# A change to a kernel

A Trainium2 kernel in raw Bass. Each change is traced through the code before it is run; then its result is given, and at the end why.

## The inputs

From the reference program:

~~~python
D_MODEL = 1024
BATCH = 1
SEQ = 256
DEPTH = 2
ATTN_WIDTH = D_MODEL // 2
HEAD_DIM = 64
N_ATTN_HEADS = ATTN_WIDTH // HEAD_DIM
DILATED_PATTERNS = ((128, 1), (512, 4), (2048, 16))
REL_BUCKETS = 32
REL_MAX_DISTANCE = 1024
SSM_WIDTH = D_MODEL - ATTN_WIDTH
SSM_GROUP = 16
SSM_GROUPS = SSM_WIDTH // SSM_GROUP
SSM_STATE = 64
STEP_MIN = 1e-3
STEP_MAX = 1e-1
PEER_HEADS = 8
PEER_KEYS = 128
PEER_EXPERTS = PEER_KEYS * PEER_KEYS
PEER_QUERY_DIM = 128
PEER_TOPK = 16
PEER_CHUNK = 128
EPS = 1e-6
NEG_INF = -1e30
kernel_name = "hybrid_dilated_attn_s5_peer_encoder"
_drawn_inputs = setup_inputs
def setup_inputs(seed: int = 0) -> dict:
    key = jax.random.key(seed)
    ks = jax.random.split(key, 24)
    f32 = jnp.float32
    def nrm(k, shape, scale):
        return jax.random.normal(k, shape, f32) * scale
    mix_in = 3 * ATTN_WIDTH + SSM_WIDTH
    ssm_shape = (DEPTH, 2, SSM_GROUPS, SSM_STATE)
    return {
        "x": nrm(ks[0], (BATCH, SEQ, D_MODEL), 1.0),
        "w_in": nrm(ks[1], (DEPTH, D_MODEL, mix_in), D_MODEL ** -0.5),
        "w_out": nrm(ks[2], (DEPTH, D_MODEL, D_MODEL), D_MODEL ** -0.5),
        "rel_bias": nrm(ks[3], (REL_BUCKETS, N_ATTN_HEADS), 0.5),
        "g_attn": 1.0 + nrm(ks[4], (DEPTH, ATTN_WIDTH), 0.05),
        "g_ssm": 1.0 + nrm(ks[5], (DEPTH, SSM_WIDTH), 0.05),
        "norm_mix": 1.0 + nrm(ks[6], (DEPTH, D_MODEL), 0.05),
        "norm_ffn": 1.0 + nrm(ks[7], (DEPTH, D_MODEL), 0.05),
        "lam_re": -0.5 + nrm(ks[8], ssm_shape, 0.01),
        "lam_im": math.pi * jnp.arange(SSM_STATE, dtype=f32) + nrm(ks[9], ssm_shape, 0.01),
        "log_step": jax.random.uniform(ks[10], (DEPTH, 2, SSM_GROUPS), f32,
                                       minval=math.log(STEP_MIN), maxval=math.log(STEP_MAX)),
        "b_re": nrm(ks[11], (DEPTH, 2, SSM_GROUPS, SSM_STATE, SSM_GROUP), (2 * SSM_GROUP) ** -0.5),
        "b_im": nrm(ks[12], (DEPTH, 2, SSM_GROUPS, SSM_STATE, SSM_GROUP), (2 * SSM_GROUP) ** -0.5),
        "c_re": nrm(ks[13], (DEPTH, 2, SSM_GROUPS, SSM_GROUP, SSM_STATE), (2 * SSM_STATE) ** -0.5),
        "c_im": nrm(ks[14], (DEPTH, 2, SSM_GROUPS, SSM_GROUP, SSM_STATE), (2 * SSM_STATE) ** -0.5),
        "d_skip": nrm(ks[15], (DEPTH, SSM_WIDTH), 1.0),
        "w_glu": nrm(ks[16], (DEPTH, SSM_WIDTH, 2 * SSM_WIDTH), SSM_WIDTH ** -0.5),
        "w_query": nrm(ks[17], (DEPTH, D_MODEL, PEER_HEADS * PEER_QUERY_DIM), D_MODEL ** -0.5),
        "sub_keys": nrm(ks[18], (DEPTH, 2, PEER_HEADS, PEER_KEYS, PEER_QUERY_DIM // 2),
                         (PEER_QUERY_DIM // 2) ** -0.5),
        "expert_u": nrm(ks[19], (DEPTH, PEER_EXPERTS, D_MODEL), D_MODEL ** -0.5),
        "expert_v": nrm(ks[20], (DEPTH, PEER_EXPERTS, D_MODEL), PEER_HEADS ** -0.5),
        "norm_final": 1.0 + nrm(ks[21], (D_MODEL,), 0.05),
    }
def setup_inputs(seed=0):
    import zlib
    import numpy as np
    out = dict(_drawn_inputs(seed))
    spreads = {}
    factors = {}
    for name, (base, spread) in spreads.items():
        noise = np.random.default_rng([zlib.crc32(name.encode()), seed]).standard_normal(out[name].shape)
        drawn = base * np.exp(spread * noise) if base else spread * noise
        out[name] = __import__('jax').numpy.asarray(drawn.astype(out[name].dtype))
    for name, factor in factors.items():
        out[name] = (out[name] * factor).astype(out[name].dtype)
    return out
~~~

## The kernel

This version passes the check below. Parts that the changes do not touch are left out, as marked.

~~~python
import concourse.bass as bass
from concourse import mybir
from contextlib import ExitStack
F32 = mybir.dt.float32
F32R = mybir.dt.float32r
U32 = mybir.dt.uint32
ALU = mybir.AluOpType
ACT = mybir.ActivationFunctionType
AX = mybir.AxisListType
P = 128
D = 1024
S = 256
DEPTH = 2
AW = 512
HD = 64
NH = 8
NQ = 4
DC = D // P
TT = S // P
NT = 8
PAIRS = NT // 2
PH = 8
PK = 128
TOPK = 16
EPS = 1e-6
ROUND = 12582912.0
GRID14 = 768.0
TWO_PI_A = 6.28125
TWO_PI_B = 0.0019353071795864769
INV_TWO_PI = 0.15915494309189535
TWO_PI_BELOW = 6.28318501
HALF_PI = 1.5707963267948966
LOWEST = -3.0e38
NCONST = 3 * P + 32
TOEP = 2 * S
HEAD_UPS = 6
EARLY = HEAD_UPS * PH
AHEAD = 8
HOT = 4
SLOTS = 6
BATCHES = 4
N_BATCH = S // HOT
EARLY_LD = EARLY // 4
U_LD = EARLY // 4 + (PK - EARLY) // 2
# ... lines 45 to 50 stand in the diff
def second_count(t):
    return sum((u % 8 in BY_DVE) == (t % 8 in BY_DVE) for u in range(t + 1))
SECONDS = (second_count(N_BATCH - 1), N_BATCH - second_count(N_BATCH - 1))
V_LD = EARLY_LD + (PK - EARLY) // 2
WIDE_AT = EARLY + AHEAD
WIDE = PK - WIDE_AT
WIDE_AHEAD = 4
assert HOT * BATCHES * PK == 2 * D
assert EARLY % 8 == 0 and AHEAD == 2 * WIDE_AHEAD and (WIDE - WIDE_AHEAD) % 4 == 0
def encoder(nc, x, w_in, w_out, w_glu, w_query, keys, expert_u, expert_v, rel_bias, gains,
            norm_final, ssm_par, ssm_b, ssm_c, consts, bucket_rows, out):
    ctx = ExitStack()
    with ctx:
        def sb(name, shape, dt=F32):
            return ctx.enter_context(nc.sbuf_tensor(name, shape, dt))
        def sem(name):
            return ctx.enter_context(nc.semaphore(name))
        cst = sb("cst", [P, NCONST])
        ident, antiident, iota = cst[:, 0:P], cst[:, P:2 * P], cst[:, 2 * P:3 * P]
        steps_ab = cst[:, 3 * P:3 * P + 32]
        iota16 = cst[:, 2 * P:2 * P + TOPK]
        gain = sb("gain", [P, 28])
        g_mix, g_ffn, g_cat, d_skip = gain[:, 0:8], gain[:, 8:16], gain[:, 16:24], gain[:, 24:28]
        tiny = sb("tiny", [P, 4])
        eps_c, half_pi_c, one_c = tiny[:, 0:1], tiny[:, 1:2], tiny[:, 2:3]
        apart = sb("apart", [P, HOT, PK])
        fence = sb("fence", [P, 5])
        side = sb("side", [P, 3 * 2 * NT * 32])
        sel_T = side[:, 0:3 * S].rearrange("p (k t) -> p k t", k=3)
        h_hl = sb("h_hl", [P, 2, DC, S], F32R)
        u_hl = [sb(f"u_hl{i}", [P, 2, DC, P], F32R) for i in range(2)]
        v_hl = [sb(f"v_hl{i}", [P, 2, D], F32R) for i in range(2)]
        w_hl = [sb(f"w_hl{i}", [P, 2, S], F32R) for i in range(2)]
        u_raw = [sb(f"u_raw{i}", [P, DC, P]) for i in range(2)]
        v_raw_all = sb("v_raw", [P, 2 * D])
        v_raw = [v_raw_all[:, i * D:(i + 1) * D] for i in range(2)]
        u_all = v_raw_all[:, :].rearrange("p (q r t) -> p q r t", q=NQ, r=2)
        act_w = sb("act_w", [P, 2, S])
        hot1 = [v_raw[b // 2][:, b % 2 * HOT * PK:(b % 2 + 1) * HOT * PK].rearrange("p (j n) -> p j n", j=HOT)
                for b in range(BATCHES)]
        hot1_pair = [v_raw[i].rearrange("p (j n) -> p j n", j=2 * HOT) for i in range(2)]
        hot2 = [rows.rearrange("p r t -> p (r t)").rearrange("p (j n) -> p j n", j=HOT)
                for rows in (w_hl[0][:, :, :], w_hl[1][:, :, :], act_w[:, :, :])]
        hot2.append(side[:, 3 * S:3 * S + HOT * PK].rearrange("p (j n) -> p j n", j=HOT))
        early_hl = [u_hl[0][:, :, :, :], u_hl[1][:, :, :, :]] + [
            v_hl[i][:, :, :].rearrange("p r (k n) -> p r k n", k=DC) for i in range(2)]
        iota_ps_cols = slice(S, S + PK)
        h_raw = v_hl[1][:, :, :].rearrange("p r n -> p (r n)").bitcast(F32).rearrange("p (k t) -> p k t", k=DC)
        early_raw = [u_raw[i][:, :, :].rearrange("p k n -> p (k n)") for i in range(2)] + v_raw
        arena = sb("arena", [P, PK * S])
        gates = arena[:, :].rearrange("p (c t) -> p c t", t=S)
        at = [0]
        def take(words):
            at[0] += words
            assert at[0] <= PK * S
            return arena[:, at[0] - words:at[0]]
        xs_f = take(TT * D)
# ... lines 108 to 163 left out
        assert big + DC * D + TT * D >= EARLY * S
# ... lines 165 to 201 left out
        ps = ctx.enter_context(nc.psum_tensor("ps", [P, 8, 512], F32))
# ... lines 203 to 284 left out
        s_gmul = sem("s_gmul")
        s_gates = sem("s_gates")
        s_u_ld = [sem(f"s_u_ld{i}") for i in range(2)]
        s_v_ld = [sem(f"s_v_ld{i}") for i in range(2)]
        s_vu_ld = [sem(f"s_vu_ld{i}") for i in range(2)]
        s_uv_ld = [sem(f"s_uv_ld{i}") for i in range(2)]
        s_u_hi = sem("s_u_hi")
        s_v_hi = sem("s_v_hi")
        s_u_lo = sem("s_u_lo")
        s_v_lo = sem("s_v_lo")
        s_u_mm = sem("s_u_mm")
# ... lines 296 to 299 left out
        s_wt = sem("s_wt")
# ... lines 301 to 310 left out
        def _(sp):
# ... lines 312 to 353 left out
            def layer(l, more):
                sp.wait_ge(s_layer, 1 + l)
                with sp.Fori(0, NQ - 1) as q:
# ... lines 357 to 377 left out
                def first_u(k):
                    sp.dma_start(early_raw[k], expert_u[bass.ds(l * PK + k, 1), :, :]
# ... lines 380 to 398 left out
                def next_v(c, s):
                    sp.wait_ge(s_v_lo, l * PK + c - 1)
                    load_v(l, c, v_raw[s], s_v_ld[s])
                def early_v(c, k):
                    load_v(l, c, early_raw[k], s_vu_ld[k] if k < 2 else s_v_ld[k - 2])
                def early_u(c, k):
                    sp.dma_start(early_raw[k], expert_u[bass.ds(l * PK + c, 1), :, :]
# ... lines 406 to 414 left out
                with sp.Fori(0, PH // 2 - 1) as hp:
# ... lines 416 to 419 left out
                for c in range(EARLY, EARLY + FREE_AHEAD + 2):
                    sp.wait_ge(s_u_lo, l * SPLIT + c - (3 if c < EARLY + 2 else 1))
                    load_u(l, c, c % 2)
                    if c == EARLY + 1:
                        sp.wait_ge(s_u_mm, 2 + l * PK + EARLY)
                        sp.dma_start(h_raw, hT).then_inc(s_hraw, 16)
                for c in range(EARLY + FREE_AHEAD + 2, EARLY + AHEAD):
                    sp.wait_ge(s_u_mm, 2 + l * PK + c - 1)
                    load_u(l, c, c % 2)
                for s in range(2):
                    sp.wait_ge(s_u_mm, 2 + l * PK + EARLY + AHEAD - 1 + s)
                    early_v(s, s)
                sp.wait_ge(s_hot_free, 4 + (l + 1) * N_BATCH)
                early_v(2, 2)
                early_v(3, 3)
                with sp.Fori(0, EARLY // 4 - 1) as i:
                    for k in range(4):
                        sp.wait_ge(s_v_lo, l * PK + i * 4 + k + 1)
                        early_v(i * 4 + k + 4, k)
                for s in range(2):
                    sp.wait_ge(s_v_lo, l * PK + EARLY - 3 + s)
                    load_u(l, EARLY + AHEAD + s, s)
                for s in range(2):
                    next_v(EARLY + s, s)
                sp.wait_ge(s_wt, l * PK + PAR_READ)
                load_par(l + 1 if more else l)
                for j in range(8):
                    next_v(EARLY + j + 2, j % 2)
                    if j % 2:
                        next_u(WIDE_AT + 2 + j // 2, j // 2 % 2)
                    if j == 0:
                        sp.wait_ge(s_wt, l * PK + EARLY)
# ... lines 452 to 463 left out
                with sp.Fori(0, (WIDE - WIDE_AHEAD - 2) // 2 - 1) as i:
# ... lines 465 to 471 left out
            with sp.Fori(0, DEPTH - 1) as l:
# ... lines 473 to 480 left out
        def _(pe):
# ... lines 482 to 495 left out
            with pe.Fori(0, DEPTH) as l:
# ... lines 497 to 696 left out
                def up(c, hl, bank, o):
# ... lines 698 to 703 left out
                    m.then_inc(s_u_mm, 1)
                def up_wide(c, hl, bank):
# ... lines 706 to 715 left out
                    high(DC - 1).then_inc(s_u_mm, 1)
# ... lines 717 to 719 left out
                def raw_chunk(n):
                    j, k = divmod(n, DC)
                    j += FREE_AHEAD
                    if k == 0:
                        pe.wait_ge(s_u_ld[j % 2], 16 * (l * U_LD + EARLY_LD + j // 2 + 1))
                        if j == FREE_AHEAD:
                            pe.wait_ge(s_hraw, 16 * (l + 1))
                        if j == 4:
                            pe.wait_ge(s_gelu, 2 + l * PK + EARLY)
# ... lines 729 to 731 left out
                    if k == DC - 1:
                        m.then_inc(s_u_mm, 1)
                def up_ahead(c, j, hl):
                    up(c, hl, AHEAD_BANK[j], AHEAD_HALF[j] * S)
                def down(c, s, first=False, last=False):
                    n = l * PK + c
                    pe.wait_ge(s_v_lo, n + 1)
                    pe.wait_ge(s_wt, n + 1)
                    terms = ((0, 0), (0, 1), (1, 0))
                    for a in range(TT):
                        for j, (wp, vp) in enumerate(terms):
                            for half in range(2):
                                m = pe.matmul(ps[:, 2 * a + half, :], w_hl[s][:, wp, a * P:(a + 1) * P],
                                              v_hl[s][:, vp, half * 512:(half + 1) * 512],
                                              start=(first and j == 0), stop=(last and j == 2))
                    m.then_inc(s_v_mm, 1)
                def query(h, s, nth):
                    pe.wait_ge(s_wq[s], 32 * (l * (PH // 2) + nth + 1))
                    for k in range(DC):
                        m = pe.matmul(ps[:, 6, 0:S], wq_slot[s][:, k, :], hT[:, k, :],
                                      start=(k == 0), stop=(k == DC - 1))
                    m.then_inc(s_q, 1)
                def head_scores(h, s):
                    ih = l * PH + h
                    pe.wait_ge(s_qh, ih + 1)
                    pe.wait_ge(s_sc_sb, 1 + ih)
                    for half in range(2):
                        for a in range(TT):
                            m = pe.matmul(ps[:, half, a * PK:(a + 1) * PK],
                                          qh[half * 64:half * 64 + 64, a * P:(a + 1) * P],
                                          key_slot[half * 64:half * 64 + 64, s, :], start=True, stop=True)
                    m.then_inc(s_sc, 1)
                def head(h, s, following, nth):
                    for j in range(HEAD_UPS):
                        up_early(h * HEAD_UPS + j, (s * HEAD_UPS + j) % 4)
                        if following and j == 2:
                            query(h + 1, 1 - s, nth)
                        if following and j == 4:
                            head_scores(h + 1, 1 - s)
                first_query(1)
                pe.wait_ge(s_hlo, TT * (l + 1))
                head_scores(0, 0)
                with pe.Fori(0, PH // 2 - 1) as hp:
                    head(hp * 2, 0, True, hp)
                    head(hp * 2 + 1, 1, True, hp + 1)
                head(PH - 2, 0, True, PH // 2 - 1)
                head(PH - 1, 1, False, 0)
                up_ahead(EARLY, 0, early_hl[0])
                up_ahead(EARLY + 1, 1, early_hl[1])
                pe.wait_ge(s_sel, l + 1)
                for k in range(3):
                    for a in range(TT):
                        m = pe.transpose(ps[:, 2 + k // 2, (k % 2) * S + a * P:(k % 2) * S + (a + 1) * P],
                                         sel[:, k, a, :, :].rearrange("p h j -> p (h j)"), ident)
                m.then_inc(s_seltr, 1)
                up_ahead(EARLY + 2, 2, early_hl[2])
                pe.wait_ge(s_selT, l + 1)
                for chunk in range(CHUNKS_FIRST):
                    raw_chunk(chunk)
                chunk = CHUNKS_FIRST
                for t in range(N_BATCH):
                    b, batch = t % BATCHES, l * N_BATCH + t
                    pe.wait_ge(s_gates, batch + 2)
                    pe.wait_ge(s_gated, batch + 1)
                    by = 0 if t % 8 in BY_DVE else 1
                    pe.wait_ge(s_hot2[by], l * SECONDS[by] + second_count(t))
                    for j in range(HOT):
                        m = pe.matmul(ps[:, t % GATE_BANKS, j * P:(j + 1) * P], hot2[t % BATCHES][:, j, :].bitcast(F32),
                                      hot1[b][:, j, :], start=True, stop=True)
                    m.then_inc(s_hot_free, 1)
                    if t % 3 < 2 and chunk < RAW * DC:
                        raw_chunk(chunk)
                        chunk += 1
                assert chunk == RAW * DC
                down(0, 0, first=True)
                down(1, 1)
                with pe.Fori(0, EARLY // 2 - 1) as i:
                    for s in range(2):
                        down(i * 2 + s + 2, s)
                for j in range(AHEAD):
                    c = EARLY + j
                    down(c, j % 2)
                    if j % 2:
                        pe.wait_ge(s_gelu, 2 + l * PK + c + 1)
                        up_wide(WIDE_AT + j // 2, early_hl[j // 2 % 2], AHEAD_BANK[j])
                with pe.Fori(0, (WIDE - WIDE_AHEAD) // 4) as i:
                    for j in range(4):
                        c = i * 4 + j + WIDE_AT
                        down(c, j % 2)
                        pe.wait_ge(s_pre_late, l * WIDE + i * 4 + j + 1)
                        up_wide(c + WIDE_AHEAD, early_hl[j % 2], AHEAD_BANK[2 * j])
                for c in range(PK - WIDE_AHEAD, PK):
                    down(c, c % 2, last=(c == PK - 1))
        @block.scalar
        def _(act):
            AHEAD_BANK = (6, 6, 7, 7, 4, 4, 5, 5)
            AHEAD_HALF = (0, 1, 0, 1, 0, 1, 0, 1)
            def fenced(func=ACT.Copy):
                act.activation(fence[0:1, 0:1], fence[0:1, 1:2], func)
            def table_of(func):
                act.drain()
                act.activation(fence[0:1, 0:1], fence[0:1, 1:2], func)
            def step_sizes(l):
                act.wait_ge(s_par, 16 * (l + 1))
                act.activation(sm[:, 0, :], par[:, 2, :], ACT.Exp).then_inc(s_p1, 1)
            def step_powers(l):
                act.wait_ge(s_p2, l + 1)
                act.activation(sm[:, 3, :], sm[:, 2, :], ACT.Exp)
                act.activation(sm[:, 9, :], sm[:, 7, :], ACT.Sin, scale=TWO_PI_BELOW)
                act.activation(sm[:, 8, :], sm[:, 7, :], ACT.Abs)
                act.drain()
                act.activation(sm[:, 10, :], sm[:, 8, :], ACT.Sin, scale=-TWO_PI_BELOW, bias=half_pi_c)\
                    .then_inc(s_p3, 1)
            act.wait_ge(s_memset, 1)
            step_sizes(0)
            step_powers(0)
            act.wait_ge(s_toep_mm, 1)
            act.activation(toep_sb, ps[0:NH, 0, :], ACT.Copy).then_inc(s_toep_sb, 1)
            act.wait_ge(s_toep_sb, 1)
            act.dma_start(toep_d.ap(), toep_sb).then_inc(s_toep_d, 16)
            def squares(src, n, j, scratch):
                return act.activation(scratch[:, 0:n], src, ACT.Square, accum_out=stat[:, j:j + 1])
            with act.Fori(0, DEPTH) as l:
                table_of(ACT.Sqrt)
                for a in range(TT):
                    act.wait_ge(s_xsum, l * TT + a + 1)
                    act.wait_ge(s_xin, 16 * (a + 1))
                    squares(xs[:, a, :], D, a, turn_f)
                    act.drain()
                    act.activation(stat[:, 2 + a:3 + a], stat[:, a:a + 1], ACT.Sqrt, bias=eps_c,
                                   scale=1.0 / D).then_inc(s_rms, 1)
                table_of(ACT.Sin)
                def angles(g):
# ... lines 865 to 871 left out
                def copy_u(q):
# ... lines 873 to 875 left out
                    for r, src in enumerate((ps[:, 1, S:2 * S], ps[:, 1, S:2 * S][:, ::-1])):
                        m = act.activation(u_all[:, q, r, :], src, ACT.Copy)
                    m.then_inc(s_u_sb, 1)
                def copy_qk(q):
                    act.wait_ge(s_proj, 3 + 3 * (l * NQ + q) + 2)
                    act.activation(qT, ps[:, 1, 0:S], ACT.Copy, scale=HD ** -0.5)
                    act.activation(kT, ps[:, 1, S:2 * S], ACT.Copy).then_inc(s_qk_sb, 1)
                def copy_v(q):
                    act.wait_ge(s_proj, 3 + 3 * (l * NQ + q) + 3)
                    act.wait_ge(s_pv, 1 + l * NQ + q)
                    act.activation(v_sb, ps[:, 1, 0:S].rearrange("p (a n) -> p a n", a=TT), ACT.Copy)\
# ... lines 887 to 894 left out
                def copy_probs(q, head):
                    act.wait_ge(s_ptr, 1 + (l * NQ + q) * 2 + head + 1)
                    act.activation(pT, ps[:, SCORE_BANK[head], :].rearrange("p (s a n) -> p s a n", s=2, a=TT), ACT.Copy)\
# ... lines 898 to 948 left out
                def high_u(c, s, nth):
                    act.wait_ge(s_u_ld[s], 16 * (l * U_LD + nth + 1))
                    act.wait_ge(s_u_mm, 2 + l * PK + c - 1)
                    act.activation(u_hl[s][:, 0, :, :], u_raw[s][:, :, :], ACT.Copy).then_inc(s_u_hi, 1)
                def high_early(c, k, nth, free=True):
                    if k < 2:
                        act.wait_ge(s_u_ld[k], 16 * (l * U_LD + nth + 1))
                    else:
                        act.wait_ge(s_uv_ld[k - 2], 16 * (l * EARLY_LD + nth + 1))
                    if free:
                        act.wait_ge(s_u_mm, 2 + l * PK + c - 3)
                    act.activation(early_hl[k][:, 0, :, :], early_raw[k].rearrange("p (k n) -> p k n", k=DC),
                                   ACT.Copy).then_inc(s_u_hi, 1)
                def high_ahead(j):
                    act.wait_ge(s_u_ld[j % 2], 16 * (l * U_LD + EARLY_LD + j // 2 + 1))
                    act.wait_ge(s_u_mm, 2 + l * PK + EARLY + j - 3)
                    act.activation(early_hl[j % 4][:, 0, :, :], u_raw[j % 2][:, :, :], ACT.Copy).then_inc(s_u_hi, 1)
                act.wait_ge(s_u_mm, 2 + l * PK)
                high_early(0, 0, 0, False)
                high_early(1, 1, 0, False)
                table_of(ACT.Sqrt)
                for a in range(TT):
                    act.wait_ge(s_x1, TT * l + a + 1)
                    squares(xs[:, a, :], D, a, probs_f)
                    act.drain()
                    act.activation(stat[:, 2 + a:3 + a], stat[:, a:a + 1], ACT.Sqrt, bias=eps_c,
                                   scale=1.0 / D).then_inc(s_rms, 1)
                    act.wait_ge(s_hT, (2 * l + 1) * 4 + 2 * a + 2)
                    act.activation(h_hl[:, 0, :, a * P:(a + 1) * P], hT[:, :, a * P:(a + 1) * P], ACT.Copy)\
                        .then_inc(s_hhi, 1)
                def high_v(c, s, raw, signal, nth):
                    act.wait_ge(signal, 16 * nth)
                    act.wait_ge(s_v_mm, 2 + l * PK + c - 1)
                    act.activation(v_hl[s][:, 0, :], raw, ACT.Copy).then_inc(s_v_hi, 1)
                def gelu_early(c, s):
                    act.drain()
                    act.wait_ge(s_u_mm, 2 + l * PK + c + 1)
                    fenced(ACT.Gelu)
                    act.activation(gates[:, bass.ds(c, 1), :].rearrange("p o t -> p (o t)"), ps[:, 4 + s, 0:S],
                                   ACT.Gelu).then_inc(s_gelu, 1)
                def gelu(c, j):
                    n = l * PK + c
                    if j % 2 == 0:
                        act.wait_ge(s_u_mm, 2 + n + 2)
                    act.wait_ge(s_wt, n - 1)
                    o = AHEAD_HALF[j] * S
                    act.activation(act_w[:, j % 2, :], ps[:, AHEAD_BANK[j], o:o + S], ACT.Gelu).then_inc(s_gelu, 1)
                def copy_q(h, bank=6):
                    act.wait_ge(s_q, l * PH + h + 1)
                    act.activation(qh, ps[:, bank, 0:S], ACT.Copy).then_inc(s_qh, 1)
                def copy_scores(h):
                    ih = l * PH + h
                    act.wait_ge(s_sc, 1 + ih + 1)
                    act.wait_ge(s_sc_used, 1 + ih)
                    act.activation(sc, ps[:, 0:2, 0:S].rearrange("p b (a n) -> p b a n", a=TT), ACT.Copy)\
                        .then_inc(s_sc_sb, 1)
                def head(h, s, following, nth, last=False):
                    for j in range(HEAD_UPS):
                        c, k = h * HEAD_UPS + j, s * HEAD_UPS + j
                        if not last or j < HEAD_UPS - 3:
                            high_early(c + 3, (k + 3) % 4, nth + (k + 3) // 4)
                        else:
                            high_ahead(j - HEAD_UPS + 3)
                        gelu_early(c, j % 2)
                        if following and j == 2:
                            copy_q(h + 1)
                        if following and j == 4:
                            copy_scores(h + 1)
                copy_q(0, 1)
                copy_scores(0)
                act.wait_ge(s_spill, 16 * (l + 1))
                high_early(2, 2, 0, False)
                with act.Fori(0, PH // 2 - 1) as hp:
                    head(hp * 2, 0, True, hp * 3)
# ... lines 1023 to 1032 stand in the diff
                    if t > 1:
                        act.wait_ge(s_hot2[1], l * SECONDS[1] + second_count(t) - 1)
                    for j in range(HOT):
                        o = t * HOT + j
                        m = act.activation(apart[:, j, :], iota, ACT.Square, scale=-1.0, bias=sel_T[:, 1, o:o + 1])
                    m.then_inc(s_square, 1)
                def hot_second(t):
                    act.wait_ge(s_square, l * SECONDS[1] + second_count(t))
                    act.wait_ge(s_hot_free, l * N_BATCH + t + 1)
                    act.activation(hot2[t % BATCHES], apart[:, :, :], ACT.Relu, scale=-1.0, bias=one_c)\
                        .then_inc(s_hot2[1], 1)
                act.drain()
                hot_squares(1)
                hot_second(1)
                hot_squares(3)
                for t in range(N_BATCH):
                    if t + 3 < N_BATCH and (t + 3) % 8 not in BY_DVE:
                        hot_second(t + 3)
                    if t + 4 < N_BATCH and (t + 4) % 8 not in BY_DVE:
# ... lines 1052 to 1069 stand in the diff
                def late_v(c, s, nth):
                    high_v(c, s, v_raw[s], s_v_ld[s], l * V_LD + EARLY_LD + nth + 1)
                for j in range(AHEAD):
                    if j % 2 == 0:
                        gelu(EARLY + j, j)
                        gelu(EARLY + j + 1, j + 1)
                    late_v(EARLY + j, j % 2, j // 2)
                    if j % 2:
                        high_u(WIDE_AT + j // 2, j // 2 % 2, EARLY_LD + AHEAD // 2 + j // 4)
                    if j == 0:
                        act.wait_ge(s_wt, l * PK + PAR_READ)
                        step_sizes(l + 1)
                    if j == 3:
                        step_powers(l + 1)
                    if j >= AHEAD - 2:
                        gelu_wide(j - AHEAD + 2, j % 2)
                with act.Fori(0, (WIDE - WIDE_AHEAD) // 4) as i:
                    for j in range(4):
                        late_v(i * 4 + j + WIDE_AT, j % 2, i * 2 + j // 2 + AHEAD // 2)
                        high_u(i * 4 + j + WIDE_AT + WIDE_AHEAD, j % 2,
                               i * 2 + j // 2 + EARLY_LD + (AHEAD + WIDE_AHEAD) // 2)
                        gelu_wide(i * 4 + j + 2, j % 2)
                for j in range(WIDE_AHEAD):
                    n = WIDE - WIDE_AHEAD + j
                    late_v(WIDE_AT + n, j % 2, AHEAD // 2 + n // 2)
                    if j < 2:
                        gelu_wide(n + 2, j % 2)
            table_of(ACT.Sqrt)
            act.wait_ge(s_layer, 1 + DEPTH)
            for a in range(TT):
                if a:
                    act.drain()
                squares(xs[:, a, :], D, a, turn_f)
            act.drain()
            act.activation(stat[:, 2:4], stat[:, 0:2], ACT.Sqrt, bias=eps_c, scale=1.0 / D).then_inc(s_rms, 1)
        @block.vector
        def _(dve):
            dve.memset(rel_sb, 1.0).then_inc(s_relones, 1)
            dve.memset(fence[:, :], 0.0)
            dve.memset(eps_c, EPS)
            dve.memset(one_c, 1.0)
            dve.memset(half_pi_c, HALF_PI).then_inc(s_memset, 1)
            dve.sem_inc(s_hot_free, 4)
            dve.sem_inc(s_gates, 4)
            for counter in (s_u_mm, s_v_mm, s_gelu, s_pp, s_drive):
                dve.sem_inc(counter, 2)
            for counter in (s_outc, s_outs):
                dve.sem_inc(counter, SLOTS)
            dve.sem_inc(s_proj, 3)
            dve.sem_inc(s_xsum, TT)
            dve.sem_inc(s_y, 4)
            dve.sem_inc(s_bu, NT)
            for counter in (s_layer, s_qk_sb, s_v_sb, s_attn, s_pT, s_pv, s_ysum, s_yT,
                            s_ptr, s_sc, s_sc_sb, s_sc_used):
                dve.sem_inc(counter, 1)
            def tt(o, a, b, op):
                return dve.tensor_tensor(o, a, b, op)
# ... lines 1127 to 1132 left out
            def step_angles(l):
# ... lines 1134 to 1139 left out
                dve.tensor_scalar(whole, turns, ROUND, ROUND, ALU.add, ALU.subtract)
# ... lines 1141 to 1150 left out
            def fine_angles(part):
                if part == 0:
                    dve.drain()
                    dve.tensor_scalar(sm[:, 11, :], sm[:, 6, :], GRID14, GRID14, ALU.add, ALU.subtract)
                    dve.drain()
                    tt(sm[:, 12, :], sm[:, 6, :], sm[:, 11, :], ALU.subtract)
                    dve.drain()
                    tt(angle, wide(11), ab, ALU.mult)
                if part == 1:
                    dve.drain()
                    dve.tensor_scalar(angle_t, angle, ROUND, ROUND, ALU.add, ALU.subtract)
                    dve.drain()
                    tt(angle, angle, angle_t, ALU.subtract)
# ... lines 1164 to 1172 left out
            def coefficients(l, part):
# ... lines 1174 to 1193 left out
                if part == 2:
                    dve.drain()
                    tt(f_im, f_im, tmp, ALU.subtract)
# ... lines 1197 to 1208 left out
            with dve.Fori(0, DEPTH) as l:
# ... lines 1210 to 1226 left out
                def block_turns(g):
# ... lines 1228 to 1247 left out
                    dve.tensor_scalar(tab[:, 1, tiles, :], turns_ps, ROUND, ROUND, ALU.add, ALU.subtract)
                    dve.drain()
                    tt(tab[:, 0, tiles, :], turns_ps, tab[:, 1, tiles, :], ALU.subtract).then_inc(s_turns, 1)
# ... lines 1251 to 1342 left out
                def low_h(a):
                    dve.wait_ge(s_hhi, TT * l + a + 1)
                    cols = slice(a * P, (a + 1) * P)
                    tt(h_hl[:, 1, :, cols], hT[:, :, cols], h_hl[:, 0, :, cols].bitcast(F32), ALU.subtract)\
# ... lines 1347 to 1377 left out
                    for a, b, v, i in zip(src, spare, vals, idx):
                        dve.max(v[:, 8:16], b)
                    dve.drain()
                    for a, b, v, i in zip(src, spare, vals, idx):
                        m = dve.max_index(i[:, 8:16], v[:, 8:16], b)
                    return m
                with dve.Fori(0, PH) as h:
                    ih = l * PH + h
                    dve.wait_ge(s_sc_sb, 1 + ih + 1)
                    dve.memset(fence[:, 2:3], 0.0)
                    pairs = [(b, a) for b in range(2) for a in range(TT)]
                    top16([sc[:, b, a, :] for b, a in pairs], [sc2[:, b, a, :] for b, a in pairs],
                          [t16[:, b, a, :] for b, a in pairs], [i16u[:, b, a, :] for b, a in pairs])\
                        .then_inc(s_sc_used, 1)
                    dve.drain()
                    dve.tensor_copy(i16, i16u)
                    tt(cand, t16[:, 0, :, :].unsqueeze(3).broadcast_to([P, TT, 16, 16]),
                       t16[:, 1, :, :].unsqueeze(2).broadcast_to([P, TT, 16, 16]), ALU.add)
                    dve.drain()
                    cf = [cand[:, a, :, :].rearrange("p i j -> p (i j)") for a in range(TT)]
                    top16(cf, [cand2[:, a, :] for a in range(TT)], [top[:, a, :] for a in range(TT)],
                          [cu[:, a, :] for a in range(TT)])
                    dve.drain()
                    dve.tensor_scalar(rank_u[:, 0, :, :], cu, 4, None, ALU.logical_shift_right)
                    dve.tensor_scalar(rank_u[:, 1, :, :], cu, 15, None, ALU.bitwise_and)
                    tt(sel[:, 2, :, bass.ds(h, 1), :].rearrange("p a o j -> p a (o j)"), top,
                       top[:, :, 0:1].broadcast_to([P, TT, TOPK]), ALU.subtract)
                    dve.drain()
                    dve.tensor_copy(rank, rank_u)
                    dve.drain()
                    tt(pick_r, rank_f.unsqueeze(2).broadcast_to([P, 4 * TOPK, TOPK]), over(iota16, 4 * TOPK), ALU.is_equal)
                    dve.drain()
                    for b in range(2):
                        tt(pick[:, b, :, :, :], pick[:, b, :, :, :],
                           i16[:, b, :, :].unsqueeze(2).broadcast_to([P, TT, TOPK, TOPK]), ALU.mult)
                    dve.drain()
                    for b in range(2):
                        dve.tensor_reduce(sel[:, b, :, bass.ds(h, 1), :].rearrange("p a o j -> p a (o j)"),
                                          pick[:, b, :, :, :], AX.X, ALU.add)
                    dve.drain()
                dve.memset(fence[:, 2:3], 0.0).then_inc(s_topd, 1)
                dve.wait_ge(s_gexp, l + 1)
                dve.tensor_reduce(gsum, sel[:, 2, :, :, :], AX.X, ALU.add)
                dve.drain()
                dve.reciprocal(gsum, gsum)
                dve.drain()
                tt(sel[:, 2, :, :, :], sel[:, 2, :, :, :], gsum.unsqueeze(3).broadcast_to([P, TT, PH, TOPK]),
                   ALU.mult).then_inc(s_sel, 1)
                def hot_firsts(t):
                    dve.wait_ge(s_hot_free, l * N_BATCH + t + 2)
                    tt(hot1_pair[t % BATCHES // 2], ps[:, 3, iota_ps_cols].unsqueeze(1).broadcast_to([P, 2 * HOT, PK]),
                       sel_T[:, 0, t * HOT:(t + 2) * HOT].unsqueeze(2).broadcast_to([P, 2 * HOT, PK]),
                       ALU.is_equal).then_inc(s_hot1, 2)
                def hot_second(t):
                    if t % 8 in BY_DVE:
                        dve.wait_ge(s_hot_free, l * N_BATCH + t + 1)
# ... lines 1434 to 1439 stand in the diff
                    tt(place, place, ps[:, t % GATE_BANKS, :].rearrange("p (t c) -> p c t", c=PK)[:, 0:EARLY, :],
                       ALU.mult).then_inc(s_gmul, 1)
                dve.wait_ge(s_selT, l + 1)
                hot_firsts(0)
                hot_second(0)
                dve.wait_ge(s_gelu, 2 + l * PK + EARLY)
                for t in range(N_BATCH):
                    if t + 2 < N_BATCH:
                        if t % 2 == 0:
# ... lines 1449 to 1458 stand in the diff
                        .then_inc(s_u_lo, 1)
                def weights_early(c, s):
                    dve.wait_ge(s_v_mm, 2 + l * PK + c - 1)
                    g = gates[:, bass.ds(c, 1), :].rearrange("p o t -> p (o t)")
                    dve.tensor_scalar(w_hl[s][:, 0, :], g, 1.0, None, ALU.mult)
                    dve.drain()
                    tt(w_hl[s][:, 1, :], g, w_hl[s][:, 0, :].bitcast(F32), ALU.subtract).then_inc(s_wt, 1)
                def weights(c, s):
                    n = l * PK + c
                    dve.wait_ge(s_gelu, 2 + n + 1)
                    dve.wait_ge(s_v_mm, 2 + n - 1)
                    g = gates[:, bass.ds(c, 1), :].rearrange("p o t -> p (o t)")
                    tt(w_hl[s][:, 0, :], act_w[:, s, :], g, ALU.mult)
                    tt(act_w[:, s, :], act_w[:, s, :], g, ALU.mult)
                    dve.drain()
# ... lines 1474 to 1483 stand in the diff
                    dve.wait_ge(s_wt, l * PK + WIDE_AT + n - 1)
                    dve.wait_ge(s_u_mm, 2 + l * PK + WIDE_AT + n + 1)
                    dve.tensor_reduce(act_w[:, s, :], ps[:, bank, :].rearrange("p (r t) -> p t r", r=2), AX.X, ALU.add)                        .then_inc(s_pre_late, 1)
                for j in range(AHEAD):
                    weights(EARLY + j, j % 2)
                    low_v(EARLY + j, j % 2, v_raw[j % 2])
                    if j % 2:
                        low_u(WIDE_AT + j // 2, j // 2 % 2)
                    if j >= AHEAD - 2:
                        pre_wide(j - AHEAD + 2, j % 2, WIDE_BANK[j - AHEAD + 2])
                    if j == 1:
                        step_angles(l + 1)
                    if j in (2, 3, 4, 5):
                        fine_angles(j - 2)
                    if j in (5, 6, 7):
                        coefficients(l + 1, j - 5)
                with dve.Fori(0, (WIDE - WIDE_AHEAD) // 4) as i:
                    for j in range(4):
                        c = i * 4 + j + WIDE_AT
                        weights(c, j % 2)
                        low_v(c, j % 2, v_raw[j % 2])
                        low_u(c + WIDE_AHEAD, j % 2)
                        pre_wide(i * 4 + j + 2, j % 2, WIDE_BANK[(j + 2) % 4])
                for j in range(WIDE_AHEAD):
                    n = WIDE - WIDE_AHEAD + j
                    weights(WIDE_AT + n, j % 2)
                    low_v(WIDE_AT + n, j % 2, v_raw[j % 2])
                    if j < 2:
                        pre_wide(n + 2, j % 2, WIDE_BANK[(n + 2) % 4])
                dve.wait_ge(s_v_mm, 2 + (l + 1) * PK)
                dve.wait_ge(s_xback, 16 * (l + 1))
                dve.wait_ge(s_c, 2 * (l + 2))
                for a in range(TT):
                    for half in range(2):
                        o = xs[:, a, half * 512:(half + 1) * 512]
                        m = tt(o, o, ps[:, 2 * a + half, :], ALU.add)
                        if half and a + 1 < TT:
                            m.then_inc(s_xsum, 1)
                m.then_inc(s_xsum, 1)
                dve.wait_ge(s_xsum, (l + 2) * TT)
                dve.memset(fence[:, 2:3], 0.0).then_inc(s_layer, 1)
            dve.wait_ge(s_rms, 6 * DEPTH + 1)
            dve.reciprocal(stat[:, 4:6], stat[:, 2:4])
            dve.wait_ge(s_gfin, 16)
            dve.drain()
            for a in range(TT):
                m = dve.scalar_tensor_tensor(xn[:, a, :], xs[:, a, :], stat[:, 4 + a:5 + a], gfin,
                                             ALU.mult, ALU.mult)
            m.then_inc(s_fin, 1)
        @block.gpsimd
        def _(pool):
            def tt(o, a, b, op):
                return pool.tensor_tensor(o, a, b, op)
            def low_early(l, c, k):
                pool.wait_ge(s_u_hi, l * SPLIT + c + 1)
                tt(early_hl[k][:, 1, :, :], early_raw[k].rearrange("p (k n) -> p k n", k=DC),
                   early_hl[k][:, 0, :, :].bitcast(F32), ALU.subtract).then_inc(s_u_lo, 1)
            def low_ahead(l, j):
                pool.wait_ge(s_u_hi, l * SPLIT + EARLY + j + 1)
                tt(early_hl[j % 4][:, 1, :, :], u_raw[j % 2][:, :, :],
                   early_hl[j % 4][:, 0, :, :].bitcast(F32), ALU.subtract).then_inc(s_u_lo, 1)
            def c_terms(l, raw, tmp):
# ... lines 1546 to 1548 left out
                for half in range(2):
# ... lines 1550 to 1552 left out
                    cre, cim, c = raw[:, tiles, 0, :], raw[:, tiles, 1, :], c_half[half]
# ... lines 1554 to 1557 left out
                    tt(c[:, 0, :, :], tmp[:, 0, :, :], tmp[:, 1, :, :], ALU.subtract)
                    tt(c[:, 1, :, :], tmp[:, 1, :, :], tmp[:, 0, :, :], ALU.subtract)
# ... lines 1560 to 1567 left out
            with pool.Fori(0, DEPTH) as l:
                def drives(q, n):
# ... lines 1570 to 1572 left out
                    tt(z[:, 1, :], z[:, 1, :], turn2[:, s, 0, :], ALU.subtract).then_inc(s_drive, 1)
# ... lines 1574 to 1589 left out
                with pool.Fori(0, EARLY_LD) as i:
# ... lines 1591 to 1595 left out
                for t in range(N_BATCH):
                    pool.wait_ge(s_hot1, l * N_BATCH + t + 1)
# ... lines 1598 to 1667 left out
~~~

## The check

Each version is built for the chip and then run in the instruction-level simulator with its race detector on. The run must end, and the outputs must be finite and agree with the reference within bounds. A version can fail by a data race, a semaphore race, a deadlock, NaN or inf, wrong values, a read of memory that it has not written, or a refusal by the build. The simulator fills memory that was never written with NaN and refuses most reads of bytes that still belong to an earlier tile.

## Change 1, to the kernel above

~~~diff
--- before.py
+++ after.py
@@ -45,6 +45,7 @@
 GATE_BANKS = 3
 FREE_AHEAD = 3
 RAW = AHEAD - FREE_AHEAD
+V_SPLIT_AT = N_BATCH - 5
 SPLIT = PK - RAW
 CHUNKS_FIRST = 3
 BY_DVE = (0, 2, 4, 6, 7)
@@ -1023,10 +1024,11 @@
                     head(hp * 2 + 1, 1, True, hp * 3)
                 head(PH - 2, 0, True, 3 * PH // 2 - 3)
                 head(PH - 1, 1, False, 3 * PH // 2 - 3, last=True)
+                act.activation(ps[:, 3, iota_ps_cols], iota, ACT.Copy)
+                act.drain()
                 act.wait_ge(s_topd, l + 1)
                 act.activation(sel[:, 2, :, :, :], sel[:, 2, :, :, :], ACT.Exp).then_inc(s_gexp, 1)
                 act.wait_ge(s_seltr, l + 1)
-                act.activation(ps[:, 3, iota_ps_cols], iota, ACT.Copy)
                 act.activation(sel_T[:, 0:2, :], ps[:, 2, :].rearrange("p (k t) -> p k t", k=2), ACT.Copy)
                 act.activation(sel_T[:, 2, :], ps[:, 3, 0:S], ACT.Copy).then_inc(s_selT, 1)
                 def hot_squares(t):
@@ -1052,18 +1054,24 @@
                         hot_squares(t + 4)
                     if t == 0:
                         act.wait_ge(s_hraw, 16 * (l + 1))
+                    if t == V_SPLIT_AT:
+                        act.wait_ge(s_u_mm, 2 + l * PK + EARLY + AHEAD)
+                    if V_SPLIT_AT <= t < V_SPLIT_AT + 2:
+                        k = t - V_SPLIT_AT
+                        high_v(k, k, early_raw[k], s_vu_ld[k], l * EARLY_LD + 1)
                     act.wait_ge(s_gmul, l * N_BATCH + t + 1)
                     act.activation(gates[:, EARLY:PK, t * HOT:(t + 1) * HOT],
                                    ps[:, t % GATE_BANKS, :].rearrange("p (t c) -> p c t", c=PK)[:, EARLY:PK, :],
                                    ACT.Copy).then_inc(s_gates, 1)
                 act.wait_ge(s_hot_free, 4 + (l + 1) * N_BATCH)
-                act.wait_ge(s_u_mm, 2 + l * PK + EARLY + AHEAD)
-                with act.Fori(0, EARLY // 4) as i:
+                for k in (2, 3):
+                    high_v(k, k % 2, early_raw[k], s_v_ld[k - 2], l * V_LD + 1)
+                with act.Fori(0, EARLY // 4 - 1) as i:
                     for k in range(4):
                         if k < 2:
-                            high_v(i * 4 + k, k % 2, early_raw[k], s_vu_ld[k], l * EARLY_LD + i + 1)
+                            high_v(i * 4 + k + 4, k % 2, early_raw[k], s_vu_ld[k], l * EARLY_LD + i + 2)
                         else:
-                            high_v(i * 4 + k, k % 2, early_raw[k], s_v_ld[k - 2], l * V_LD + i + 1)
+                            high_v(i * 4 + k + 4, k % 2, early_raw[k], s_v_ld[k - 2], l * V_LD + i + 2)
                 def gelu_wide(n, s):
                     act.wait_ge(s_pre_late, l * WIDE + n + 1)
                     act.activation(act_w[:, s, :], act_w[:, s, :], ACT.Gelu).then_inc(s_gelu, 1)
@@ -1434,6 +1442,10 @@
                         tt(hot2[t % BATCHES], ps[:, 3, iota_ps_cols].unsqueeze(1).broadcast_to([P, HOT, PK]),
                            sel_T[:, 1, t * HOT:(t + 1) * HOT].unsqueeze(2).broadcast_to([P, HOT, PK]),
                            ALU.is_equal).then_inc(s_hot2[0], 1)
+                def low_v(c, s, raw):
+                    dve.wait_ge(s_v_hi, l * PK + c + 1)
+                    tt(v_hl[s][:, 1, :], raw, v_hl[s][:, 0, :].bitcast(F32), ALU.subtract)\
+                        .then_inc(s_v_lo, 1)
                 def gate_early(t):
                     dve.wait_ge(s_hot_free, BATCHES + l * N_BATCH + t + 1)
                     place = gates[:, 0:EARLY, t * HOT:(t + 1) * HOT]
@@ -1449,10 +1461,8 @@
                             hot_firsts(t + 2)
                         hot_second(t + 2)
                     gate_early(t)
-                def low_v(c, s, raw):
-                    dve.wait_ge(s_v_hi, l * PK + c + 1)
-                    tt(v_hl[s][:, 1, :], raw, v_hl[s][:, 0, :].bitcast(F32), ALU.subtract)\
-                        .then_inc(s_v_lo, 1)
+                    if t == N_BATCH - 3:
+                        low_v(0, 0, early_raw[0])
                 def low_u(c, s):
                     dve.wait_ge(s_u_hi, l * SPLIT + c - RAW + 1)
                     tt(u_hl[s][:, 1, :, :], u_raw[s][:, :, :], u_hl[s][:, 0, :, :].bitcast(F32), ALU.subtract)\
@@ -1474,10 +1484,14 @@
                     tt(w_hl[s][:, 1, :], act_w[:, s, :], w_hl[s][:, 0, :].bitcast(F32), ALU.subtract)\
                         .then_inc(s_wt, 1)
                 dve.drain()
-                with dve.Fori(0, EARLY // 4) as i:
+                for k in range(4):
+                    weights_early(k, k % 2)
+                    if k:
+                        low_v(k, k % 2, early_raw[k])
+                with dve.Fori(0, EARLY // 4 - 1) as i:
                     for k in range(4):
-                        weights_early(i * 4 + k, k % 2)
-                        low_v(i * 4 + k, k % 2, early_raw[k])
+                        weights_early(i * 4 + k + 4, k % 2)
+                        low_v(i * 4 + k + 4, k % 2, early_raw[k])
                 dve.wait_ge(s_gates, 4 + (l + 1) * N_BATCH)
                 dve.memset(fence[:, 2:3], 0.0)
                 def pre_wide(n, s, bank):
~~~

### Trace

1. Hunks in order.
 - Constant `V_SPLIT_AT = N_BATCH - 5` = 59.
 - ACT: the copy of `iota` into `ps[:, 3, iota_ps_cols]` (bank 3, columns 256 to 383) moves ahead of the `s_topd` and `s_seltr` waits, with a drain.
 - ACT gate loop: at t = 59 a wait on `s_u_mm`, and `high_v(0)` and `high_v(1)` at t = 59 and 60 (`u_raw`, `v_hl`, `s_vu_ld`, `s_v_hi`). After the loop, `high_v(2)` and `high_v(3)`, then a loop shortened by one trip; the old `s_u_mm` wait is gone from that place.
 - DVE: `low_v` is defined earlier and `low_v(0)` runs at t = 61 (`v_hl[0]`, `s_v_lo`).
 - DVE: four chunks are peeled, without `low_v(0)`; the loop is shortened to chunks 4 to 47.

2. Iota move. Does a PE write to bank 3 meet it? PE transposes k = 2 into bank 3, columns 0 to 255, after `pe.wait_ge(s_sel, l + 1)`. `s_sel` follows DVE's `dve.wait_ge(s_gexp, l + 1)`, and `s_gexp` comes from the Exp that ACT issues after the copy and its drain. The collision is ordered away. The Trainium skill's PSUM page says a first matmul clears bits, not data, so columns 256 to 383 keep iota even if the transpose clears the bank's bits. In the head phase the printed writers use banks 0 and 1 (`head_scores`) and 6 (`query`), and `gelu_early` reads 4 and 5. DVE reads iota after `s_selT`, a later ACT instruction in a strict FIFO. This closes; `up_early`'s body is left out, but its banks show in `gelu_early`.

3. Can ACT reach t = 59 and get `s_u_mm` >= 2 + l*128 + 56? `RAW * DC` = 40 chunks; three run first, 37 in batches with `t % 3 < 2`. Batches 0 to 53 give 36 and t = 54 gives the 37th. PE batch 54 needs `s_gates` >= 56, that is 4 + 52 copies, t = 0 to 51. All are behind ACT at t = 59. No cycle.

4. Are the targets of `high_v(0)` and `high_v(1)` free? `v_hl[1]` is `h_raw`, read by the raw chunks, and `v_hl[0]` is `early_hl[2]`, read by `up_ahead(EARLY + 2, 2, ...)`. Both kinds of reader are counted in the 56. The hot tiles lie in `v_raw`, `w_hl`, `act_w` and `side`, none in `v_hl`. SP loads chunk 0 into `u_raw[0]` after count 55 (chunk j = 6 done) and chunk 1 into `u_raw[1]` after 56, both before SP's `s_hot_free` wait. `s_vu_ld[k]` >= 16*(l*12 + 1) is the first load of the layer. Closed.

5. DVE at t = 61 waits `s_v_hi` >= l*128 + 1. ACT signals that at t = 59 before its wait for gmul 59, which DVE has already given. No deadlock. Its write to `v_hl[0][:, 1, :]` follows the old readers through ACT's wait.

6. Counts in the shortened loops. `Fori(0, 11)` gives i = 0 to 10. PE's `Fori(0, EARLY // 2 - 1)` with chunks 2 to 47 shows the upper bound is exclusive. ACT covers i*4+k+4 = 4 to 47. For chunk 4 it asks load number l*12 + 2, the second; for chunk 6, l*52 + 2. The last, i = 10, asks l*12 + 12. These agree with SP's loads. `high_v(2)` waits `s_v_mm` >= 2 + l*128 + 1, meaning `down(0)` done; that needs `s_wt` 1 and `s_v_lo` 1 in the layer, both given by DVE without ACT. `high_v(3)` needs `down(1)`, which needs `low_v(1)`, fed at t = 60. DVE's chunk 2 also needs only `down(0)`. Progress is sound.

7. `down(0)` writes `ps[:, 2 * a + half, :]`, banks 0 to 3, which are also the three gate banks and the iota bank. What now keeps it behind their readers? Its waits are `pe.wait_ge(s_v_lo, n + 1)` and `pe.wait_ge(s_wt, n + 1)`, with n = l*128.
 - DVE readers: `s_wt` for chunk 0 comes from `weights_early(0, 0)` after the gate loop and `dve.drain()`, so DVE's reads of banks 0 to 3 are finished.
 - ACT readers: copies at t = 61, 62, 63 read banks 61 % 3 = 1, 62 % 3 = 2, 63 % 3 = 0.

8. Is there a path from those ACT copies to `down(0)`? Before the change there was: ACT issued `high_v(0)` after all 64 copies, its `s_v_hi` released `low_v(0)`, and that released `s_v_lo`. Now `s_v_hi` for chunk 0 is signalled at t = 59, ahead of copy 59, and `low_v(0)` gives `s_v_lo` at t = 61. That path carries nothing about copies 59 to 63.
 - The other wait: `weights_early` waits only `s_v_mm` >= 2 + l*128 - 1, already met. It reads `gates` rows below 48, which DVE itself wrote.
 - `gate_early(63)` waits `s_hot_free`, which PE increments, not ACT.
 - DVE's `dve.wait_ge(s_gates, 4 + (l + 1) * N_BATCH)` stands after the early loop, too late.
 - PE's own last gate wait, at t = 63, is `s_gates` >= l*64 + 65. With 4 initial counts that proves 61 copies, t = 0 to 60.
 So copies 61 to 63 have no ordering before `down(0)`.

9. Numbers for the last trip. ACT's copy 63 waits `s_gmul` >= l*64 + 64, then reads bank 0, rows `EARLY:PK`, 4 * 80 = 320 elements per partition. From that same gmul DVE goes on through drain, `tensor_scalar`, drain and `tensor_tensor` to `s_wt`, and PE then writes bank 0 with the first matmuls of `down(0)`. ACT may also be behind on copies 61 and 62. Only relative speed decides. The Trainium skill's PSUM page says a TensorE write and a ScalarE read in one bank and quadrant at once is a `PSUM_COLLISION`, and here the same bytes overlap, so gate values for chunks 48 to 127 could be replaced as well.

10. Could the ordering come from later ACT work? `high_v(2)` itself waits for `down(0)`, so it cannot precede it. `down(1)` needs `s_v_hi` 2, signalled at t = 60, before copy 60, so it is equally unguarded. The first chunk guarded by the full copies is chunk 2.

11. Weighing. Loads, trip counts, operands, iota placement and progress all hold, and no sum differs for a deadlock. The fault is the missing order between ACT's reads of banks 1, 2 and 0 at t = 61 to 63 and PE's writes in `down(0)`. It exists on every schedule as an absent dependency, in the first layer. The forecast is a data race reported on PSUM.

Verdict before the run: it fails with a data race (chance of passing: 5 in 100).

### Result

The version failed with a data race.

~~~text
PsumBankConflict: PSUM bank conflict (core 0): PE WRITE(ps) and the earlier Activation READ(ps) both use PSUM bank 0, partitions 0-31, and nothing orders them: the earlier instruction is Activation instruction #487 and engine PE is only synchronized with Activation instructions through #484.
Prior Instruction I-5574 : ACT Activation wait:S[s_gmul]>=R[Activation_tmp_5571] out=[dt.float32@arena_set+12540:[[32768, 128], [256, 80], [1, 4]]] in=[dt.float32@ps_set+48:[[4096, 128], [1, 80], [128, 4]], 0, 1, 0] func=ActivationFunctionType.Copy  update:S[s_gates]++1
Current Instruction I-3584 :  PE Matmult wait:S[s_wt]>=R[PE_tmp_3580] out=[dt.float32@ps_set:[[4096, 128], [1, 512]]] in=[dt.float32r@v_hl0_set:[[2048, 128], [1, 512]], dt.float32r@w_hl0_set:[[512, 128], [1, 128]]] start_tensor_calc=True stop_tensor_calc=False tile_size=(128, 128) tile_position=(0, 0) 
~~~

## Trying a fix

Step 8 found this. Output offset 12540 = 48 * 256 + 63 * 4 marks the bank 0 reader, #487, as copy 63; knowledge through #484 ends at copy 60. The writer is the first matmul of `down(0)`, so PE must wait there for all 64 copies' `s_gates` increments.

~~~diff
--- before.py
+++ after.py
@@ -805,4 +805,5 @@
                         chunk += 1
                 assert chunk == RAW * DC
+                pe.wait_ge(s_gates, 4 + (l + 1) * N_BATCH)
                 down(0, 0, first=True)
                 down(1, 1)
~~~

The count 4 + (l + 1) * 64 is the four initial increments plus every copy through this layer, so copies 61 to 63 precede `down(0)`. Those copies need only `s_gmul`, reached through `low_v(0)` and ACT's earlier `high_v(0)`; none waits for `down(0)`, and `high_v(2)` comes after them. No cycle arises. DVE already uses the same count. The remaining risk is a conflict in left-out lines that this stop hid. Chance of passing: 93 in 100.

The patched version passed the check.

The run passed, so the added wait closed the race and showed no deadlock; the patched version was not run on a chip. The patch cures the fault with no more order than banks 0 to 2 need: `down(0)` no longer overlaps copies 61 to 63, while the early `high_v` and `low_v` stay. Moving DVE's own `s_gates` wait ahead of `weights_early(0, 0)` would order it through `s_wt`, but would also hold DVE.

## Why change 1 failed

The Trainium skill's PSUM page makes a TensorE write beside a ScalarE read in one bank and quadrant a `PSUM_COLLISION` with wrong read data, so a chip is exposed too. Before the change the order came by way of V: all 64 copies stood ahead of `high_v(0)` on ACT, so the `s_v_lo` that `down(0)` waits on covered them. Not run on a chip.

The trace in hindsight. The forecast was right, by the real cause; steps 8 and 9 decided it. Step 6 has a false clause: it says that `s_wt` 1 and `s_v_lo` 1 are "both given by DVE without ACT", yet `low_v(0)` waits on `s_v_hi`, which ACT signals at t = 59, and DVE's gate loop needs ACT's earlier gate copies. Its clause that DVE's chunk 2 "needs only `down(0)`" is too narrow as well: that holds for the `s_v_mm` wait of `weights_early(2, 0)`, but `low_v(2)` also waits on the `s_v_hi` of `high_v(2)`. The ACT work behind `s_wt` 1 and `s_v_lo` 1 is issued before `high_v(2)`, and `high_v(2)` needs only its load and `down(0)`, so the conclusion on progress stands. The recounts hold: 40 raw chunks ending at t = 54, 4 + 52 copies for batch 54, 320 elements per partition in each copy, chunks 4 to 47 in the shortened loops. The patched version, with one wait added, settles the doubts over the iota move, the early `v_hl` writes and deadlock as far as the simulator goes. Step 2 did not have the body of `up_early` and leaned on the banks of `gelu_early`.

To carry over. When an engine's signal is moved ahead of accesses that it used to follow, list every instruction that the signal releases, directly or through another engine's signal, and that conflicts with those accesses. Then count whether its other waits still order it after the last of them.
